# A change to a kernel

A Trainium2 kernel in Tile. Each change is traced through the code before it is run; then its result is given, and at the end why.

## The inputs

From the reference program:

~~~python
D_MODEL = 1024
BATCH = 1
SEQ = 256
DEPTH = 2
D_MLSTM = D_MODEL
N_MLSTM_HEADS = 4
MLSTM_HEAD_DIM = D_MLSTM // N_MLSTM_HEADS
D_CONV = D_MODEL
N_CONV_GROUPS = 8
D_MIX = D_MLSTM + D_CONV
D_IN_PROJ = 2 * D_MLSTM + 2 * D_CONV
MLSTM_CONV_K = 4
CONFORMER_CONV_K = 31
CHUNK = 128
D_FF = 4 * D_MODEL
N_ADA = 6
EPS = 1e-6
DEPTH_2 = 1
MEM_LEN = 256
RMS_EPS = 1e-6
NEG_INF = -1e30
FORCE = 1e6
POOL_WINDOWS = (2, 4, 8, 16)
POOL_GROUPS = len(POOL_WINDOWS)
POOL_GROUP_DIM = D_MODEL // 8
POOL_WIDTH = POOL_GROUPS * POOL_GROUP_DIM
NSA_HEADS = 16
NSA_KV_HEADS = 4
NSA_GROUP = NSA_HEADS // NSA_KV_HEADS
HEAD_DIM = 64
NSA_WIDTH = NSA_HEADS * HEAD_DIM
KV_WIDTH = NSA_KV_HEADS * HEAD_DIM
CMP_LEN = 32
CMP_STRIDE = 16
SEL_BLOCK = 64
N_SELECT = 16
WINDOW = 512
NSA_Q_BLOCK = 64
X_HEADS = 4
X_HEAD_DIM = 128
X_WIDTH = X_HEADS * X_HEAD_DIM
N_BUCKETS = 32
MAX_DISTANCE = 128
PEER_HEADS = 8
N_KEYS = 128
N_EXPERTS = N_KEYS * N_KEYS
PEER_QDIM = 256
PEER_HALF = PEER_QDIM // 2
def setup_inputs(seed=0):
    out = dict(first_inputs(seed))
    for name, value in second_inputs(seed + 1).items():
        if name != "x":
            out[name + "_2"] = value
    return out
def setup_inputs(seed=0):
    import zlib
    import numpy as np
    out = dict(_drawn_inputs(seed))
    spreads = {}
    factors = {'b_conv_m': 5.224,
     'g_mh': 3.716,
     'b_dw': 3.966,
     'g_cn': 2.967,
     'b_cn': 8.0,
     'pe_k_2': 64.0,
     'g_mem_2': 8.0,
     'g_ffn_2': 5.874,
     'rel_bias_2': 3.061,
     'pool_scale_2': 3.895}
    for name, (base, spread) in spreads.items():
        noise = np.random.default_rng([zlib.crc32(name.encode()), seed]).standard_normal(out[name].shape)
        drawn = base * np.exp(spread * noise) if base else spread * noise
        out[name] = __import__('jax').numpy.asarray(drawn.astype(out[name].dtype))
    for name, factor in factors.items():
        out[name] = (out[name] * factor).astype(out[name].dtype)
    return out
~~~

## The kernel

This version passes the check below. Parts that the changes do not touch are left out, as marked.

~~~python
import math
from contextlib import ExitStack
import concourse.bass as bass
import concourse.tile as tile
from concourse import mybir
from concourse._compat import with_exitstack
F32 = mybir.dt.float32
F32R = mybir.dt.float32r
U32 = mybir.dt.uint32
AF = mybir.ActivationFunctionType
OP = mybir.AluOpType
PSUM = bass.MemoryType.PSUM
P = 128
T = 256
D = 1024
KC = 8
L1 = 2
N_B = 101
STORE = 56
EPS = 1e-6
COLS = {}
NCOL = 0
# ... lines 23 to 31 left out
CONST = {}
NCONST = 0
# ... lines 34 to 36 left out
class Stream:
    RAW, HI, LO = 4, 4, 3
    def __init__(self, nc, pool):
        self.nc, self.pool = nc, pool
        self.units = []
        self.n_dma = self.n_hi = self.n_lo = self.n_use = 0
        self.raw, self.hi, self.lo = {}, {}, {}
        self.sub = nc.vector
    def add(self, ap):
        self.units.append(ap)
    def pump(self):
        nc, n = self.nc, len(self.units)
        while True:
            moved = False
            while self.n_dma < n and self.n_dma < self.n_lo + self.RAW:
                t = self.pool.tile([P, KC, P], F32, name="wraw", tag="wraw", bufs=self.RAW)
# ... lines 53 to 57 left out
            if i < self.n_dma and i < self.n_use + self.HI:
                self.hi[i] = self.pool.tile([P, KC, P], F32R, name="whi", tag="whi", bufs=self.HI)
# ... lines 60 to 63 left out
            if i < self.n_hi and i < self.n_use + self.LO:
                self.lo[i] = self.pool.tile([P, KC, P], F32R, name="wlo", tag="wlo", bufs=self.LO)
                self.sub.tensor_tensor(out=self.lo[i], in0=self.raw.pop(i), in1=self.hi[i].bitcast(F32),
                                       op=OP.subtract)
                self.n_lo += 1
                moved = True
            if not moved:
                break
    def next(self):
        self.pump()
        i = self.n_use
        assert i < self.n_lo
        self.n_use += 1
        return self.hi.pop(i), self.lo.pop(i)
@with_exitstack
def build(ctx: ExitStack, tc: tile.TileContext, A, out, stop=None):
    nc = tc.nc
    ctx.enter_context(tc.manual_schedule())
    const = ctx.enter_context(tc.tile_pool(name="const", bufs=1))
    wp = ctx.enter_context(tc.tile_pool(name="wp", bufs=1))
    act = ctx.enter_context(tc.tile_pool(name="act", bufs=11))
    sm = ctx.enter_context(tc.tile_pool(name="sm", bufs=2))
    ps = ctx.enter_context(tc.tile_pool(name="ps", bufs=1, space=PSUM))
    dram = ctx.enter_context(tc.tile_pool(name="dram", bufs=1, space=bass.MemoryType.DRAM))
    b1_stack = ExitStack()
    b1 = b1_stack.enter_context(tc.tile_pool(name="b1", bufs=1))
    def big(name, shape=(P, KC, T), dt=F32):
        return act.tile(list(shape), dt, name=name, tag="act")
    def small(name, n=T, bufs=2):
        return sm.tile([P, n], F32, name=name, tag=name, bufs=bufs)
    def mm_bank():
        return ps.tile([P, 512], F32, name="mm", tag="mm", bufs=2)
    def aux_bank():
        return ps.tile([P, 512], F32, name="aux", tag="aux", bufs=2)
    def acc_bank():
        return ps.tile([P, 512], F32, name="acc", tag="acc", bufs=4)
    mm = nc.tensor.matmul
    sc = nc.scalar
    ve = nc.vector
    cols = const.tile([P, NCOL], F32, name="cols")
    nc.sync.dma_start(cols, A["cols"])
    def col(name, l=None, i=0, n=1):
        o, w = COLS[(name, l)] if l is not None else COLS[name]
        return cols[:, o + i:o + i + n]
    x = const.tile([P, KC, T], F32, name="x")
    nc.sync.dma_start(x, A["xT"])
    cst = const.tile([P, NCONST], F32, name="cst")
    nc.sync.dma_start(cst, A["cst"])
    def cc(name, i=0, n=None):
        o, w = CONST[name]
        return cst[:, o + i:o + i + (n or w)]
    ident = cc("ident")
    eps = const.tile([P, 1], F32, name="eps")
    nc.gpsimd.memset(eps, EPS)
    ones = {}
    for d in (1, 128, 256):
        ones[d] = const.tile([P, P], F32, name=f"ones{d}")
        nc.gpsimd.memset(ones[d], 1.0 / d)
    table = [None]
    def tab(name):
        if table[0] != name:
            sc.preload_act_table_set(name)
            table[0] = name
    LNEXP, SILU, EXP = "natural_log_exp_and_others", "silu_and_others", "exp_and_others"
    pending = []
    def flush():
        while pending:
            pending.pop(0)()
    def split_chunk(src, hi, lo):
        sc.copy(hi, src)
        pending.append(lambda: ve.tensor_tensor(out=lo, in0=src, in1=hi.bitcast(F32), op=OP.subtract))
    later = []
    def run_later():
        while later:
            later.pop(0)()
    bgq, fillq = [], []
    def step(q, n):
        while n > 0 and q:
            try:
                next(q[0])
                n -= 1
            except StopIteration:
                q.pop(0)
    def bg(n):
        step(bgq, n)
    def fill(n):
        step(fillq, n)
    def finish(g):
        for _ in g:
            pass
    ws = Stream(nc, wp)
    def three(o, hi, lo, rhs, start, stop):
        xh, xl = rhs
        mm(o, hi, xh, start=start, stop=False)
        mm(o, hi, xl, start=False, stop=False)
        mm(o, lo, xh, start=False, stop=stop)
    def unit(rhs, o, start, stop):
        flush()
        hi, lo = ws.next()
        for k in range(KC):
            three(o, hi[:, k, :], lo[:, k, :], rhs[k], start and k == 0, stop and k == KC - 1)
            if k == 3:
                run_later()
    def unit_pair(rhs, outs):
        flush()
        w = [ws.next() for _ in outs]
        for k in range(KC):
            for o, (hi, lo) in zip(outs, w):
                three(o, hi[:, k, :], lo[:, k, :], rhs[k], k == 0, k == KC - 1)
            if k == 3:
                run_later()
    def pairs(hi, lo):
        return [(hi[:, k, :], lo[:, k, :]) for k in range(KC)]
    def sum_acc(o, sq, k):
        mm(o[:, :T], ones[1], sq, start=k == 0, stop=k == KC - 1)
    def rstd_of(o):
        r = small("rs_r")
        tab(LNEXP)
        sc.activation(r, o[:, :T], AF.Ln, bias=eps, scale=1.0 / D)
        sc.activation(r, r, AF.Exp, scale=-0.5)
        return r
    def sumsq(src):
        o = aux_bank()
        for k in range(KC):
            q = small("sq", bufs=2)
            sc.activation(q, src[:, k, :], AF.Square)
            sum_acc(o, q, k)
        return o
    def modulated(src, o, scale, shift):
        r = rstd_of(o)
        hi, lo = big("h_h", dt=F32R), big("h_l", dt=F32R)
        for k in range(KC):
            t = small("ta", bufs=3)
            ve.tensor_tensor(out=t, in0=src[:, k, :], in1=r, op=OP.mult)
            h = small("tb", bufs=3)
            sc.activation(h, t, AF.Identity, bias=0.0 if shift is None else shift[:, k:k + 1],
                          scale=scale[:, k:k + 1])
            flush()
            split_chunk(h, hi[:, k, :], lo[:, k, :])
        fill(2)
        return pairs(hi, lo)
    def premod(l, g, isc):
        s = b1.tile([P, KC], F32, name="premod", tag="premod", bufs=2)
        ve.scalar_tensor_tensor(out=s, in0=mods[l][:, isc * 8:isc * 8 + 8], scalar=1.0, in1=col(g, l, n=8),
                                op0=OP.add, op1=OP.mult)
        return s
    def gated(l, g, igt):
        s = b1.tile([P, KC], F32, name="gated", tag="gated", bufs=2)
        ve.tensor_tensor(out=s, in0=mods[l][:, igt * 8:igt * 8 + 8], in1=col(g, l, n=8), op=OP.mult)
        return s
    def evict_y(o, y, k, gcol, so):
        q = small("sq", bufs=2)
        sc.activation(q, o, AF.Square)
        sc.activation(y[:, k, :], o, AF.Identity, scale=gcol[:, k:k + 1])
        sum_acc(so, q, k)
    def residual(y, so):
        r = rstd_of(so)
        fill(2)
        o = aux_bank()
        for k in range(KC):
            t = small("ta", bufs=3)
            ve.tensor_tensor(out=t, in0=y[:, k, :], in1=r, op=OP.mult)
            ve.tensor_tensor(out=x[:, k, :], in0=x[:, k, :], in1=t, op=OP.add)
            q = small("sq", bufs=2)
            sc.activation(q, x[:, k, :], AF.Square)
            sum_acc(o, q, k)
            if k % 2:
                fill(1)
        return o
    tab(SILU)
    csil = const.tile([P, KC], F32, name="csil")
    sc.activation(csil, col("c", n=8), AF.Silu)
    crep = const.tile([P, KC, 32], F32, name="crep")
    ve.tensor_copy(crep, csil[:, :, None].to_broadcast([P, KC, 32]))
    mods = [const.tile([P, 48], F32, name=f"mod{l}") for l in range(L1)]
    def ada(l, third, bank, ahead, eng):
        wt = {}
        def load(kc):
            if kc < KC:
                wt[kc] = big("wada", (P, 4, 512))
                eng.dma_start(wt[kc], A["w_ada"][l, kc * P:(kc + 1) * P, third * 2048:(third + 1) * 2048])
        for kc in range(ahead):
            load(kc)
        yield
        o = bank()
        for kc in range(KC):
            w = wt.pop(kc)
            for g in range(4):
                mm(o[32 * g:32 * g + 32, :], crep[:, kc, :], w[:, g, :], start=kc == 0, stop=kc == KC - 1,
                   tile_position=(0, 32 * g))
            load(kc + ahead)
            yield
        row = b1.tile([P, 512], F32, name="wide", tag="wide", bufs=3)
        sc.copy(row, o)
        yield
        tr = bank()
        for b in range(4):
            nc.tensor.transpose(tr[:, b * P:(b + 1) * P], row[:, b * P:(b + 1) * P], ident)
        m = mods[l][:, third * 16:(third + 1) * 16]
        src = tr.rearrange("p (b g r) -> p g b r", b=4, g=4)[:, :, :, 0]
        ve.tensor_tensor(out=m.rearrange("p (g b) -> p g b", b=4), in0=src,
                         in1=col("b_ada", l, third * 16, 16).rearrange("p (g b) -> p g b", b=4), op=OP.add)
        yield
    rvd = dram.tile([16, 384], F32, name="rvd")
    def bias_rows():
        relx = b1.tile([33, 16], F32, name="relx")
        nc.gpsimd.memset(relx[32:33, :], -1e30)
        nc.sync.dma_start(relx[0:32, :], A["rel"])
        oh = b1.tile([P, 512], F32, name="wide", tag="wide", bufs=3)[0:33, 0:384]
        nc.sync.dma_start(oh, A["buckets"])
        o = aux_bank()
        mm(o[0:16, 0:384], relx, oh, start=True, stop=True)
        rv = b1.tile([P, 512], F32, name="wide", tag="wide", bufs=3)[0:16, 0:384]
        ve.tensor_copy(rv, o[0:16, 0:384])
        nc.gpsimd.dma_start(rvd, rv)
    memo = {}
    def memory_prep():
        mt = big("mem")
        nc.gpsimd.dma_start(mt, A["memT"])
        o = sumsq(mt)
        r = rstd_of(o)
        hi, lo = big("mem_h", dt=F32R), big("mem_l", dt=F32R)
        for k in range(KC):
            t = small("tb", bufs=3)
            ve.scalar_tensor_tensor(out=t, in0=mt[:, k, :], scalar=col("g_mem_2", i=k), in1=r, op0=OP.mult, op1=OP.mult)
            split_chunk(t, hi[:, k, :], lo[:, k, :])
            flush()
        memo["h"] = pairs(hi, lo)
        memo["kv"] = big("mkv", (P, 2, 4, T))
    def memory_keys():
        for c in range(4):
            o = mm_bank()
            hi, lo = ws.next()
            for k in range(KC):
                three(o[:, :T], hi[:, k, :], lo[:, k, :], memo["h"][k], k == 0, k == KC - 1)
                if k % 2:
                    yield
            sc.copy(memo["kv"][:, 0, c, :], o[:, :T])
    def memory_values():
        outs = [mm_bank(), mm_bank()]
        for _ in token_major(memo["h"], outs, 4, 512):
            yield
        for s in range(2):
            sc.copy(memo["kv"][:, 1, 2 * s:2 * s + 2, :].rearrange("p a b -> p (a b)"), outs[s])
    def token_major(rhs, outs, n_units, n):
        per = 1024 // n
        for u in range(n_units):
# ... lines 311 to 313 left out
            for s in range(2):
                for i in range(per):
# ... lines 316 to 322 left out
                    if n == 512 or i % 2:
                        yield
    if stop is None or stop < 2:
        for l in range(L1 if stop is None else stop + 1):
            for u in range(54):
                ws.add(A["wA"][l, u])
            if l == 1 and stop is None:
                for u in range(4):
                    ws.add(A["wB"][u])
            for u in range(54, 118):
                ws.add(A["wA"][l, u])
    if stop is None or stop >= 2:
        for u in range(4 if stop is None else 0, N_B):
            ws.add(A["wB"][u])
        for j in range(STORE):
# ... lines 338 to 342 left out
    cvd = [dram.tile([D, 288], F32, name=f"cvd{l}") for l in range(L1)]
    def layer(l, xo):
        h = modulated(x, xo, premod(l, "g_pre_mix", 1), mods[l][:, 0:8])
        tab(SILU)
        wg = b1.tile([P, 24, 32], F32, name="wg", tag="wg", bufs=1)
# ... lines 348 to 354 left out
        def conv_load(c):
            if c >= KC:
                return
            r = b1.tile([P, 4, 284], F32, name="cwin", tag="cwin", bufs=2)
# ... lines 359 to 363 left out
            t = b1.tile([P, 32, 32], F32, name="ctap", tag="ctap", bufs=2)
# ... lines 365 to 367 left out
        def conv31(c):
            o = aux_bank()
            r, t = win.pop(c)
            for k in range(8):
                for g in range(4):
                    mm(o[32 * g:32 * g + 32, 0:T], t[:, g * 8 + k, :], r[:, g, 4 * k:4 * k + T], start=k == 0,
                       stop=k == 7, tile_position=(0, 32 * g))
                if k % 2:
                    yield
            conv_load(c + 2)
            sc.activation(cv[:, c, :], o[:, 0:T], AF.Identity, bias=col("b_dw", l, c), scale=0.5)
        def conv_norm(c2):
# ... lines 380 to 383 left out
            sq = b1.tile([P, 512], F32, name="wide", tag="wide", bufs=3)
# ... lines 385 to 387 left out
            s2 = b1.tile([P, 512], F32, name="wide", tag="wide", bufs=3)
# ... lines 389 to 393 left out
        for c in range(KC):
# ... lines 395 to 404 left out
            ap = b1.tile([P, 288], F32, name="apad", tag="apad", bufs=2)
# ... lines 406 to 415 left out
        def conv4(c):
            t = small("ta", bufs=3)
            xm = xms.pop(c)
            ve.tensor_scalar(t, xm[:, 0:T], col("w_conv_m", l, c * 4), col("b_conv_m", l, c), op0=OP.mult,
                             op1=OP.add)
            for k in range(1, 4):
                ve.scalar_tensor_tensor(out=t, in0=xm[:, k:k + T], scalar=col("w_conv_m", l, c * 4 + k), in1=t,
                                        op0=OP.mult, op1=OP.add)
            xc = small("tb", bufs=3)
            sc.activation(xc, t, AF.Silu)
            split_chunk(xc, xch[:, c, :], xcl[:, c, :])
        for c in range(KC):
            o = mm_bank()
            unit(h, o[:, :T], True, True)
            xm = xms[c] = b1.tile([P, 3 + T], F32, name="xm", tag="xm", bufs=3)
# ... lines 431 to 437 left out
        hg = b1.tile([P, KC], F32, name="hg", tag="hg", bufs=2)
# ... lines 439 to 455 left out
        vsum = b1.tile([P, 2, 4], F32, name="vsum", tag="vsum", bufs=1)
        for hp in range(2):
# ... lines 458 to 473 left out
        def transpose_v(c2):
            o = aux_bank()
            for j in range(2):
                c = 2 * c2 + j
                for s in range(2):
                    nc.tensor.transpose(o[:, j * T + s * P:j * T + (s + 1) * P],
                                        v[:, s, c // 2, (c % 2) * P:(c % 2 + 1) * P], ident)
            ve.tensor_copy(vT[:, 2 * c2:2 * c2 + 2, :].rearrange("p a b -> p (a b)"), o)
# ... lines 482 to 515 left out
        sc.activation(ft, ft, AF.Exp, scale=-1.0)
        sc.activation(ft, ft, AF.Ln, bias=1.0)
# ... lines 518 to 520 left out
        def scores(hd):
            so = acc_bank()
            ss.append(so)
            for k in range(2):
                kc = hd * 2 + k
                mm(so[:, 0:T], kk[:, kc, 0:P], q[:, kc, :], start=k == 0, stop=k == 1)
            for k in range(2):
                kc = hd * 2 + k
                mm(so[:, T:384], kk[:, kc, P:], q[:, kc, P:], start=k == 0, stop=k == 1)
# ... lines 530 to 540 left out
        negm = b1.tile([P, 512], F32, name="wide", tag="wide", bufs=3)[:, 0:384]
        ve.tensor_scalar(negm[:, 0:T], mx, -1.0, None, op0=OP.mult)
        ve.tensor_scalar(negm[:, T:], mx[:, P:], -1.0, None, op0=OP.mult)
        rc = b1.tile([P, 2, 4], F32, name="rc", tag="rc", bufs=1)
        ve.tensor_copy(rc, rT[:, 0:T].rearrange("p (s h r) -> p s h r", s=2, h=4)[:, :, :, 0])
        ve.tensor_tensor(out=emt, in0=bcum, in1=mx, op=OP.add)
        nv = b1.tile([P, 2, 4], F32, name="nv", tag="nv", bufs=1)
# ... lines 548 to 550 left out
        def weights(hd):
            wb = mm_bank()
            mm(wb[:, 0:384], cc("sel_b", hd * P, P), negm, start=True, stop=True)
            w = b1.tile([P, 384], F32, name="mw", tag="mw", bufs=2)
            tab(LNEXP)
            sc.activation(w[:, 0:T], wb[:, 0:T], AF.Exp, bias=rc[:, 0, hd:hd + 1])
            sc.activation(w[:, T:], wb[:, T:384], AF.Exp, bias=rc[:, 1, hd:hd + 1])
            for o in (0, T):
                nc.gpsimd.affine_select(w[:, o:o + P], w[:, o:o + P], pattern=[[1, P]], compare_op=OP.is_ge,
                                        fill=0.0, base=0, channel_multiplier=-1)
            wts.append(w)
        weights(0)
        sc.activation(emt, emt, AF.Exp, scale=-1.0)
        den = aux_bank()
        nsb = big("nsb")
        for hd in range(4):
            for s in range(2):
                ve.tensor_scalar(v[:, s, hd, :], v[:, s, hd, :], nv[:, s, hd:hd + 1], None, op0=OP.add)
            sw = b1.tile([P, 384], F32, name="msw", tag="msw", bufs=2)
            ve.scalar_tensor_tensor(out=sw, in0=ss[hd][:, 0:384], scalar=1.0 / 16, in1=wts[hd], op0=OP.mult,
                                    op1=OP.mult)
            if hd < 3:
                weights(hd + 1)
            bg(1)
            no = acc_bank()
            for e in range(2):
                mm(no[:, e * T:(e + 1) * T], v[:, 0, hd, e * P:(e + 1) * P], sw[:, 0:T], start=True, stop=False)
# ... lines 578 to 582 left out
            sq = b1.tile([P, 512], F32, name="wide", tag="wide", bufs=3)
            sc.activation(sq, no, AF.Square)
            ve.tensor_tensor(out=nsb[:, 2 * hd:2 * hd + 2, :], in0=no.rearrange("p (a b) -> p a b", a=2),
                             in1=sz[:, 2 * hd:2 * hd + 2, :], op=OP.mult)
            for e in range(2):
                mm(den[32 * hd:32 * hd + 32, T:], ones[256][:, 0:32], sq[:, e * T:(e + 1) * T], start=e == 0,
                   stop=e == 1, tile_position=(0, 32 * hd))
        dd, vv = rows[:, 0, :], rows[:, 1, :]
        sc.activation(dd, den[:, 0:T], AF.Abs)
        ve.tensor_tensor(out=dd, in0=dd, in1=emt, op=OP.max)
        ve.scalar_tensor_tensor(out=dd, in0=dd, scalar=EPS, in1=dd, op0=OP.mult, op1=OP.mult)
        ve.tensor_tensor(out=vv, in0=den[:, T:], in1=dd, op=OP.add)
# ... lines 595 to 597 left out
        sc.activation(vv, vv, AF.Exp, scale=-0.5)
        bg(4)
        hmh, hml = big("hm_h", dt=F32R), big("hm_l", dt=F32R)
        for hd in range(4):
            o = acc_bank()
            mm(o[:, 0:T], cc("sel_b", hd * P, P), vv, start=True, stop=True)
            for e in range(2):
                c = hd * 2 + e
                ve.tensor_tensor(out=nsb[:, c, :], in0=nsb[:, c, :], in1=o[:, 0:T], op=OP.mult)
                flush()
                split_chunk(nsb[:, c, :], hmh[:, c, :], hml[:, c, :])
            bg(1)
        bg(10000)
        ah, al = big("a_h", dt=F32R), big("a_l", dt=F32R)
        hm = pairs(hmh, hml)
        accs = [acc_bank() for _ in range(4)]
        yo = [accs[m // 2][:, (m % 2) * T:(m % 2 + 1) * T] for m in range(KC)]
        tab(SILU)
        for m in range(KC):
            unit(hm, yo[m], m % 2 == 0, False)
            sc.activation(cv[:, m, :], cv[:, m, :], AF.Silu, bias=col("b_cn", l, m), scale=col("g_cn", l, m))
            split_chunk(cv[:, m, :], ah[:, m, :], al[:, m, :])
        if l == 0:
            fillq.append(ada(1, 0, mm_bank, 4, nc.gpsimd))
            fill(1)
        elif stop is None:
            memory_prep()
            fillq.append(memory_keys())
        gc = gated(l, "g_post_mix", 2)
        y = big("y")
        so = aux_bank()
        for m in range(KC):
            unit(pairs(ah, al), yo[m], False, m % 2 == 1)
            if m % 2:
                evict_y(yo[m - 1], y, m - 1, gc, so)
                evict_y(yo[m], y, m, gc, so)
        xo = residual(y, so)
        h = modulated(x, xo, premod(l, "g_pre_mlp", 4), mods[l][:, 24:32])
        fill(1000)
        accs = [acc_bank() for _ in range(4)]
        yo = [accs[m // 2][:, (m % 2) * T:(m % 2 + 1) * T] for m in range(KC)]
        gc = gated(l, "g_post_mlp", 5)
        so = None
        fs = []
        def square(c, o, fh, fl):
            r = small("ta", bufs=3)
            sc.activation(r, o, AF.Relu)
            f = small("tb", bufs=3)
            sc.activation(f, r, AF.Square)
            split_chunk(f, fh[:, c, :], fl[:, c, :])
        for kg in range(4):
            fh, fl = big("f_h", dt=F32R), big("f_l", dt=F32R)
            for c in range(KC):
                if kg == 0 and c < 2:
                    if c == 0:
                        o2 = [mm_bank()[:, :T] for _ in range(2)]
# ... lines 654 to 659 left out
            if kg == 3:
                y = big("y")
                so = aux_bank()
                if l == 0:
                    fillq.append(ada(1, 1, mm_bank, 4, nc.gpsimd))
                    fill(1)
                elif stop is None:
                    fillq.append(memory_values())
            for m in range(KC):
                unit(pairs(fh, fl), yo[m], kg == 0 and m % 2 == 0, kg == 3 and m % 2 == 1)
                if kg == 3 and m % 2:
                    evict_y(yo[m - 1], y, m - 1, gc, so)
                    evict_y(yo[m], y, m, gc, so)
        return residual(y, so)
    bias_rows()
    if stop is None or stop < 2:
        finish(ada(0, 0, mm_bank, 8, nc.sync))
        xo = sumsq(x)
        for l in range(L1):
            xo = layer(l, xo)
# ... lines 680 to 682 left out
    else:
        xo = sumsq(x)
    b1_stack.close()
    if stop is not None and stop < 2:
        nc.sync.dma_start(out, x)
        return
    if stop is not None:
        memory_prep()
        finish(memory_keys())
        finish(memory_values())
    wk_stack = ctx.enter_context(ExitStack())
    wk = wk_stack.enter_context(tc.tile_pool(name="wk", bufs=1))
    wcmp = big("wcmp", (P, 2, 16, 64))
    nc.sync.dma_start(wcmp, A["wcmp"])
    pe = wk.tile([P, 2, 16], F32, name="pe")
    nc.sync.dma_start(pe, A["pe"])
    wgrp = wk.tile([P, 4, P], F32, name="wgrp")
# ... lines 700 to 702 left out
    for g2 in range(2):
        tz = big("tz", (P, KC, T))
        nc.sync.dma_start(tz, bass.AP(tensor=src.tensor, offset=src.offset + g2 * 8 * 384,
                                      ap=[[1, P], [384, 8], [1, T]]))
        tzs.append(tz)
    kcz = wk.tile([P, 4, 32], F32, name="kcz")
    nc.gpsimd.memset(kcz, 0.0)
    vcx = wk.tile([P, 2, 4, 32], F32, name="vcx")
    nc.gpsimd.memset(vcx, 0.0)
    vcr = wk.tile([P, 4, 4, 64], F32, name="vcr")
    nc.gpsimd.memset(vcr, 0.0)
    tcm = wk.tile([P, 2, 16, 32], F32, name="tcm")
    nc.gpsimd.memset(tcm, -1e30)
    up = wk.tile([P, 16 + T], F32, name="up")
# ... lines 717 to 722 left out
    def tokens(i, outs):
        tok = wk.tile([P, 4, T], F32, name="tok", tag="st", bufs=2)
# ... lines 725 to 729 left out
        blk = wk.tile([P, 16, 4, 15], F32, name="blk", tag="pt", bufs=2)
# ... lines 731 to 735 left out
    def compress(i, blk):
        o = aux_bank()
        for l in range(16):
            for hf in range(2):
# ... lines 740 to 748 left out
    def spread_vc():
        tr = aux_bank()
        for gp in range(2):
            nc.tensor.transpose(tr[:, gp * P:(gp + 1) * P], vcx[:, gp].rearrange("p a b -> p (a b)"), ident)
        for r in range(4):
            b = slice(32 * r, 32 * r + 32)
            ve.tensor_copy(vcr[b, r].rearrange("p a b -> p (a b)"), tr[b, 0:T])
# ... lines 756 to 763 left out
    bgs = wk.tile([P, 2, 3, 16], F32, name="bgs")
# ... lines 765 to 768 left out
    def spread_gates():
        tr = aux_bank()
        for t in range(2):
            nc.tensor.transpose(tr[:, t * P:(t + 1) * P], bgT[:, t * P:(t + 1) * P], ident)
        ve.tensor_scalar(bgs.rearrange("p t b h -> p t (b h)"),
                         tr[:, 0:T].rearrange("p (t n) -> p t n", t=2)[:, :, 0:48], 1.0, 0.5, op0=OP.add,
                         op1=OP.mult)
        ve.tensor_scalar(bgs[:, 0, 0, :], bgs[:, 0, 0, :], cc("has"), None, op0=OP.mult)
# ... lines 777 to 790 left out
    pct = wk.tile([P, 4, T], F32, name="pct")
    def cmp_steps(g):
# ... lines 793 to 803 left out
        p = wk.tile([P, 2, 4, 32], F32, name="pc", tag="pc", bufs=2)
# ... lines 805 to 807 left out
        m = wk.tile([P, 2, 4], F32, name="cm", tag="cm", bufs=2)
# ... lines 809 to 823 left out
    def cmp_all():
        gens = [cmp_steps(g) for g in range(4)]
        for n in range(7):
            for g in range(3, -1, -1):
                if 0 <= n - g < 4:
                    next(gens[g])
            yield
# ... lines 831 to 846 left out
    def cross():
# ... lines 848 to 851 left out
        def c1(t, h2):
            if h2 == 0:
                ps_[t] = (wk.tile([P, 4, T], F32, name="xp", tag="st", bufs=2),
                          wk.tile([P, 4], F32, name="xm4", tag="xm4", bufs=2),
                          wk.tile([P, 4], F32, name="xf4", tag="xf4", bufs=2))
# ... lines 857 to 868 left out
        def c2(t):
            p, m, f = ps_[t]
            ve.reciprocal(f, f)
            for hd in range(4):
                ve.tensor_scalar(p[:, hd, :], p[:, hd, :], f[:, hd:hd + 1], None, op0=OP.mult)
        def c3(t, h2):
            p = ps_[t][0]
            tr = aux_bank()
            for j in range(2):
                for mb in range(2):
                    nc.tensor.transpose(tr[:, (j * 2 + mb) * P:(j * 2 + mb + 1) * P],
                                        p[:, 2 * h2 + j, mb * P:(mb + 1) * P], ident)
            sc.copy(pt[:, 2 * h2:2 * h2 + 2, :, t * P:(t + 1) * P].rearrange("p a b t -> p (a b) t"),
                    tr.rearrange("p (a t) -> p a t", a=4))
        def c4(hd):
            o = aux_bank()
            for mb in range(2):
                vv = mkv[:, 1].rearrange("p a b -> p (a b)")[:, mb * 512 + hd * P:mb * 512 + (hd + 1) * P]
                mm(o[:, 0:T], vv, pt[:, hd, mb, :], start=mb == 0, stop=mb == 1)
            split_chunk(o[:, 0:T], xo2[0][:, 0, hd, :], xo2[0][:, 1, hd, :])
# ... lines 889 to 909 left out
    vt = wk.tile([P, 2, 2, T], F32, name="vt")
    for br in range(2):
# ... lines 912 to 915 left out
        for s in range(2):
            sc.copy(vt[:, br, s, :], vo[s][:, :T])
        bg(2)
    def att_scores(u):
        g, tch, rp = u
        gp = g // 2
        ns = T if tch else P
        st = wk.tile([P, 2, 2, ns], F32, name="st", tag="st", bufs=2)
        for i in range(2):
            hd = g * 4 + rp * 2 + i
            o = acc_bank()
            rhs = kz[:, g, :].rearrange("p (b s) -> p b s", b=2)[:, :, 0:ns]
            mm(o[:, 0:2 * ns], q[:, gp * 4 + rp * 2 + i, tch * P:(tch + 1) * P], rhs, start=True, stop=True)
            tz = tzs[hd // 8][:, hd % 8, ns - 1::-1]
            ve.tensor_tensor(out=st[:, i], in0=o[:, 0:2 * ns].rearrange("p (b s) -> p b s", b=2),
                             in1=tz[:, None, :].to_broadcast([P, 2, ns]), op=OP.add)
        s4 = st.rearrange("p i b s -> p (i b) s")
        m = wk.tile([P, 2, 2], F32, name="sm4", tag="sm4", bufs=3)
        m4 = m.rearrange("p i b -> p (i b)")
        ve.tensor_reduce(m4, s4, axis=mybir.AxisListType.X, op=OP.max, negate=True)
        f = wk.tile([P, 2, 2], F32, name="sf4", tag="sf4", bufs=3)
        f4 = f.rearrange("p i b -> p (i b)")
        for n in range(4):
            sc.activation(s4[:, n, :], s4[:, n, :], AF.Exp, bias=m4[:, n:n + 1], accum_out=f4[:, n:n + 1])
        return st, f
    def att_scale(u, st, f):
        g, tch, rp = u
        s4 = st.rearrange("p i b s -> p (i b) s")
        f4 = f.rearrange("p i b -> p (i b)")
        ve.reciprocal(f4, f4)
        hd = g * 4 + rp * 2
        ve.tensor_tensor(out=f, in0=f, in1=bgs[:, tch, 1:3, hd:hd + 2].rearrange("p b h -> p h b"), op=OP.mult)
        for n in range(4):
            ve.tensor_scalar(s4[:, n, :], s4[:, n, :], f4[:, n:n + 1], None, op0=OP.mult)
    def att_transpose(u, st):
        g, tch, rp = u
        nb = 2 if tch else 1
        pt = wk.tile([P, 2 * nb, 2, P], F32, name="pt", tag="pt", bufs=2)
        for b2 in range(nb):
            tr = aux_bank()
            for j in range(2):
                br, sb = (b2, j) if nb == 2 else (j, 0)
                for i in range(2):
                    nc.tensor.transpose(tr[:, (j * 2 + i) * P:(j * 2 + i + 1) * P], st[:, i, br, sb * P:(sb + 1) * P],
                                        ident)
            sc.copy(pt[:, 2 * b2:2 * b2 + 2].rearrange("p a i t -> p (a i t)"), tr)
        return pt
    onhl = []
    def att_values(u, pt):
        g, tch, rp = u
        nb = 2 if tch else 1
        gp, hf = g // 2, g % 2
        r = slice(64 * hf, 64 * hf + 64)
        o = aux_bank()
        for n in range(2 * nb):
            br, sb = (n // 2, n % 2) if nb == 2 else (n, 0)
            mm(o[r, 0:T], vt[:, br, sb, g * 64:(g + 1) * 64], pt[:, n].rearrange("p i t -> p (i t)"), start=n == 0,
               stop=False, tile_position=(0, 64 * hf))
        for i in range(2):
            mm(o[r, i * P:(i + 1) * P], vcr[:, rp * 2 + i, g, :], pct[:, g, tch * P:(tch + 1) * P], start=False,
               stop=i == 1, tile_position=(0, 64 * hf))
        c = gp * 4 + rp * 2
        o2 = o[r, 0:T].rearrange("p (i t) -> p i t", i=2)
        split_chunk(o2, onhl[0][r, c:c + 2, tch * P:(tch + 1) * P], onhl[1][r, c:c + 2, tch * P:(tch + 1) * P])
    def attention():
        onhl.extend((big("on_h", dt=F32R), big("on_l", dt=F32R)))
        us = [(g, tch, rp) for g in range(4) for rp in range(2) for tch in (1, 0)]
        n = len(us)
        sts, pts = {}, {}
        for i in range(n + 2):
            if 0 <= i - 1 < n:
                att_scale(us[i - 1], *sts[i - 1])
            if i < n:
                sts[i] = att_scores(us[i])
            yield
            if 0 <= i - 1 < n:
                pts[i - 1] = att_transpose(us[i - 1], sts.pop(i - 1)[0])
            if 0 <= i - 2 < n:
                att_values(us[i - 2], pts.pop(i - 2))
            yield
    pl2 = big("pl_hl", (P, 2, 4, T), F32R)
    plh, pll = pl2[:, 0], pl2[:, 1]
    def pool_mix(g, pl):
        o = mm_bank()
        mm(o[:, :T], wgrp[:, g, :], pl, start=True, stop=True)
        t = small("tb", bufs=3)
        sc.activation(t, o[:, :T], AF.Copy, scale=col("pool_scale_2", i=g))
        split_chunk(t, plh[:, g, :], pll[:, g, :])
    for g in range(4):
# ... lines 1005 to 1009 left out
        d = 1
        while d < w:
            b = small("pa", 16 + T, bufs=2)
            ve.tensor_tensor(out=b[:, d:], in0=a[:, d:], in1=a[:, 0:16 + T - d], op=OP.add)
            nc.gpsimd.memset(b[:, 0:d], 0.0)
            a = b
            d *= 2
        pl = small("ta", bufs=3)
        ve.scalar_tensor_tensor(out=pl, in0=a[:, 16:], scalar=1.0 / w, in1=up[:, 16:], op0=OP.mult,
                                op1=OP.subtract)
        ve.tensor_tensor(out=pl[:, 0:16], in0=a[:, 16:32], in1=cc("rcnt", g * 16, 16), op=OP.mult)
        ve.tensor_tensor(out=pl[:, 0:16], in0=pl[:, 0:16], in1=up[:, 16:32], op=OP.subtract)
        later.append(lambda g=g, pl=pl: pool_mix(g, pl))
        bg(2)
    bg(1000)
    bgq.append(attention())
    mg = big("mg")
    def merge(br, c, y):
        o = mm_bank()
        unit(h, o[:, :T], True, True)
        sg = small("sg")
        sc.activation(sg, o[:, :T], AF.Tanh, scale=0.5)
        bg(1)
        o = mm_bank()
        flush()
        y(o[:, :T], c)
        if br == 0:
            ve.scalar_tensor_tensor(out=mg[:, c, :], in0=sg, scalar=1.0, in1=o[:, :T], op0=OP.add, op1=OP.mult)
        else:
            t = small("ta", bufs=3)
            ve.scalar_tensor_tensor(out=t, in0=sg, scalar=1.0, in1=o[:, :T], op0=OP.add, op1=OP.mult)
            ve.tensor_tensor(out=mg[:, c, :], in0=mg[:, c, :], in1=t, op=OP.add)
    half = {}
    def y_half(rh, rl, key):
        def f(o, c):
            if c % 2 == 0:
                half[key] = ws.next()
            hi, lo = half[key]
            for k in range(4):
                n = (c % 2) * 4 + k
                three(o, hi[:, n, :], lo[:, n, :], (rh[:, k, :], rl[:, k, :]), k == 0, k == 3)
        return f
# ... lines 1052 to 1064 left out
    def project(c, o):
        ve.scalar_tensor_tensor(out=x[:, c, :], in0=o[:, :T], scalar=0.5, in1=x[:, c, :], op0=OP.mult, op1=OP.add)
        sq = small("sq", bufs=2)
        sc.activation(sq, x[:, c, :], AF.Square)
        later.append(lambda: sum_acc(xo, sq, c))
# ... lines 1070 to 1084 left out
    pp = ctx.enter_context(tc.tile_pool(name="pp", bufs=1))
    h = modulated(x, xo, col("g_ffn_2", n=8), None)
    sk = big("sk", (P, 16, P))
    nc.sync.dma_start(sk, A["sk"])
    iota = pp.tile([P, P], F32, name="iota")
    nc.gpsimd.iota(iota, pattern=[[1, P]], base=0, channel_multiplier=0, allow_small_or_imprecise_dtypes=True)
    sv = pp.tile([P, 2, 16, 16], F32, name="sv")
    iu = pp.tile([P, 2, 16, 16], U32, name="iu")
    icol, jcol, gcol = [pp.tile([P, T], F32, name=n) for n in ("icol", "jcol", "gcol")]
    def top16(src, val, idx):
        w = pp.tile([P, T], F32, name="tk", tag="tk", bufs=2)[:, 0:src.shape[-1]]
        ve.max(val[:, 0:8], src)
        ve.max_index(idx[:, 0:8], val[:, 0:8], src)
        ve.match_replace(w, val[:, 0:8], src, -3e38)
        ve.max(val[:, 8:16], w)
        ve.max_index(idx[:, 8:16], val[:, 8:16], w)
    def keys(grp, t, bank):
        for i in range(4):
            hp = grp * 4 + i
            top16(bank[:, i * P:(i + 1) * P], sv[:, t, hp, :], iu[:, t, hp, :])
            yield
    def route(t):
        X = mybir.AxisListType.X
        fi = pp.tile([P, 16, 16], F32, name="fi", tag="fi", bufs=1)
        ve.tensor_copy(fi, iu[:, t])
        cand = pp.tile([P, 8, 16, 16], F32, name="cand", tag="st8", bufs=2)
        s2 = sv[:, t].rearrange("p (h s) k -> p h s k", s=2)
        f2 = fi.rearrange("p (h s) k -> p h s k", s=2)
        ve.tensor_tensor(out=cand, in0=s2[:, :, 0, :, None].to_broadcast([P, 8, 16, 16]),
                         in1=s2[:, :, 1, None, :].to_broadcast([P, 8, 16, 16]), op=OP.add)
        best = pp.tile([P, 8, 16], F32, name="best", tag="best", bufs=1)
        pos = pp.tile([P, 2, 8, 16], U32, name="pos", tag="pos", bufs=1)
        yield
        for hd in range(8):
            top16(cand[:, hd].rearrange("p a b -> p (a b)"), best[:, hd, :], pos[:, 0, hd, :])
            yield
        ve.tensor_scalar(pos[:, 1], pos[:, 0], 15, None, op0=OP.bitwise_and)
        ve.tensor_scalar(pos[:, 0], pos[:, 0], 4, None, op0=OP.logical_shift_right)
        pf = pp.tile([P, 2, 8, 16], F32, name="pf", tag="pf", bufs=1)
        ve.tensor_copy(pf, pos)
        top = pp.tile([P, 8], F32, name="top", tag="top", bufs=1)
        ve.tensor_copy(top, best[:, :, 0])
        ve.tensor_tensor(out=best, in0=best, in1=top[:, :, None].to_broadcast([P, 8, 16]), op=OP.subtract)
        sc.activation(best, best, AF.Exp)
        sm8 = pp.tile([P, 8], F32, name="sm8", tag="sm8", bufs=1)
        ve.tensor_reduce(sm8, best, axis=X, op=OP.add)
        ve.reciprocal(sm8, sm8)
        ve.tensor_tensor(out=best, in0=best, in1=sm8[:, :, None].to_broadcast([P, 8, 16]), op=OP.mult)
        yield
        dst = [best.rearrange("p h k -> p (h k)")]
        for s in range(2):
            eq = pp.tile([P, 8, 16, 16], F32, name="eq", tag="st8", bufs=2)
            ve.tensor_tensor(out=eq.rearrange("p h k a -> p (h k) a"),
                             in0=pf[:, s].rearrange("p h k -> p (h k)")[:, :, None].to_broadcast([P, P, 16]),
                             in1=iota[:, None, 0:16].to_broadcast([P, P, 16]), op=OP.is_equal)
            yield
            ve.tensor_tensor(out=eq, in0=eq, in1=f2[:, :, s, None, :].to_broadcast([P, 8, 16, 16]), op=OP.mult)
            yield
            ids = pf[:, s].rearrange("p h k -> p (h k)")
            ve.tensor_reduce(ids, eq.rearrange("p h k a -> p (h k) a"), axis=X, op=OP.add)
            dst.append(ids)
            yield
        tr = aux_bank()
        for n, d in enumerate(dst):
            nc.tensor.transpose(tr[:, n * P:(n + 1) * P], d, ident)
        for n, d in enumerate((gcol, icol, jcol)):
            ve.tensor_copy(d[:, t * P:(t + 1) * P], tr[:, n * P:(n + 1) * P])
        yield
    NB = 4
    NBG = 2
    wd = dram.tile([16, P, P * 16], F32, name="wd")
    def onehots(b):
        oa = pp.tile([P, NB, P], F32, name="oa", tag="oa", bufs=2)
        ob = pp.tile([P, NB, P], F32, name="ob", tag="ob", bufs=2)
        for i in range(NB):
            t = b * NB + i
            ve.tensor_scalar(oa[:, i, :], iota, icol[:, t:t + 1], None, op0=OP.is_equal)
            ve.tensor_scalar(ob[:, i, :], iota, jcol[:, t:t + 1], gcol[:, t:t + 1], op0=OP.is_equal, op1=OP.mult)
        return oa, ob
    def weights():
        nxt = onehots(0)
        stg = None
        for b in range(T // NB):
            oa, ob = nxt
            if b + 1 < T // NB:
                nxt = onehots(b + 1)
            o = aux_bank()
            for i in range(NB):
                mm(o[:, i * P:(i + 1) * P], oa[:, i, :], ob[:, i, :], start=True, stop=True)
            if b % 4 == 0:
                stg = pp.tile([P, P, 16], F32, name="stg", tag="st8", bufs=2)
            sc.copy(stg[:, :, (b % 4) * NB:(b % 4 + 1) * NB], o.rearrange("p (t j) -> p j t", t=NB))
            if b % 4 == 3:
                sc.dma_start(wd[b // 4, :, :], stg.rearrange("p j t -> p (j t)"))
            yield
    ws.sub = nc.gpsimd
    gens = []
    for grp in range(4):
        while len(gens) > 2 and not all(g.gi_frame is None for g in gens[:-2]):
            bg(1)
        banks = [acc_bank(), acc_bank()]
        for i in range(4):
            hp = grp * 4 + i
            o = mm_bank()
            unit(h, o[:, :T], True, True)
            qc = small("ta", bufs=3)
            sc.copy(qc, o[:, :T])
            for t in range(2):
                mm(banks[t][:, i * P:(i + 1) * P], qc[:, t * P:(t + 1) * P], sk[:, hp, :], start=True, stop=True)
            bg(2)
        for t in range(2):
            g = keys(grp, t, banks[t])
            gens.append(g)
            bgq.append(g)
    for t in range(2):
        bgq.append(route(t))
    bgq.append(weights())
    store = [big(f"store{i}") for i in range(STORE // 8)]
    def slot(j):
        j %= STORE
        return store[j // 8][:, j % 8, :]
    def u_unit(j):
        o = mm_bank()
        unit(h, o[:, :T], True, True)
        return o
    for j in range(STORE):
        o = u_unit(j)
        sc.activation(slot(j), o[:, :T], AF.Gelu)
        bg(NBG)
    bg(10000)
    ws.sub = nc.vector
    wts = {}
    def load_w(jb):
        w = big("wt", (P, 16, 8, 16))
        nc.sync.dma_start(w.rearrange("p g j t -> p g (j t)"),
                          wd[:, :, jb * 128:(jb + 1) * 128].rearrange("g p n -> p g n"))
        wts[jb] = w
    def weighted(j):
        if j % 8 == 0:
            if j == 0:
                load_w(0)
            if j // 8 + 1 < 16:
                load_w(j // 8 + 1)
        w = wts[j // 8][:, :, j % 8, :]
        g = small("ta", bufs=3)
        ve.tensor_tensor(out=g.rearrange("p (a b) -> p a b", a=16), in0=slot(j).rearrange("p (a b) -> p a b", a=16),
                         in1=w, op=OP.mult)
        return g
    def split(g):
        gh = pp.tile([P, T], F32R, name="gh", tag="gh", bufs=2)
        gl = pp.tile([P, T], F32R, name="gl", tag="gl", bufs=2)
        split_chunk(g, gh, gl)
        flush()
        return gh, gl
    accs = [acc_bank() for _ in range(4)]
    yo = [accs[m // 2][:, (m % 2) * T:(m % 2 + 1) * T] for m in range(KC)]
    nxt = split(weighted(0))
    for j in range(P):
# ... lines 1243 to 1247 left out
        hi, lo = ws.next()
        if g is not None:
            nxt = split(g)
        for c in range(KC):
            mm(yo[c], hi[:, c, :], gh, start=j == 0 and c % 2 == 0, stop=False)
            mm(yo[c], lo[:, c, :], gh, start=False, stop=False)
            mm(yo[c], hi[:, c, :], gl, start=False, stop=j == P - 1 and c % 2 == 1)
    xo = aux_bank()
    for c in range(KC):
        ve.tensor_tensor(out=x[:, c, :], in0=x[:, c, :], in1=yo[c], op=OP.add)
        sq = small("sq", bufs=2)
# ... lines 1259 to 1266 left out
def layout(inp):
    import numpy as np
    f = {k: np.asarray(v) for k, v in inp.items()}
    def colmat(v, w):
        return v.reshape(w, P).T
    def actT(v):
        return v.reshape(T, KC, P).transpose(2, 1, 0)
    cols = np.zeros((P, NCOL), np.float32)
    def put(name, l, a):
        o, w = COLS[(name, l)] if l is not None else COLS[name]
        cols[:, o:o + w] = a
# ... lines 1278 to 1293 left out
    def putc(name, a):
        o, w = CONST[name]
        cst[:, o:o + w] = a
# ... lines 1297 to 1303 left out
    def tiles(w):
        K, M = w.shape
        return w.reshape(K // P, P, M // P, P).transpose(2, 1, 0, 3)
# ... lines 1307 to 1331 left out
    def kvc(i):
        return w2[:, o_kv + 256 * i:o_kv + 256 * (i + 1)]
    def rows(w, n):
        return w.reshape(w.shape[0] * n // 1024 // P, 1024 // n, P, n).transpose(0, 2, 1, 3).reshape(-1, P, KC, P)
    def halves(w):
        t = tiles(w)
        return t.reshape(4, 2, P, 4, P).transpose(0, 2, 1, 3, 4).reshape(4, P, KC, P)
# ... lines 1339 to 1374 left out
def kernel(**inputs):
# ... lines 1376 to 1380 left out
    aps = {n: nc.dram_tensor(n, a.shape, mybir.dt.from_np(a.dtype), kind="ExternalInput").ap()
           for n, a in arrays.items()}
    out = nc.dram_tensor("out", (P, KC, T), F32, kind="ExternalOutput").ap()
# ... lines 1384 to 1388 left out
~~~

## The check

Each version is built for the chip and then run in the instruction-level simulator with its race detector on. The run must end, and the outputs must be finite and agree with the reference within bounds. A version can fail by a data race, a semaphore race, a deadlock, NaN or inf, wrong values, a read of memory that it has not written, or a refusal by the build. The simulator fills memory that was never written with NaN and refuses most reads of bytes that still belong to an earlier tile. Tile gives a tile its slot at its first write; tiles of one tag take their slots in the order in which the code first writes them, while other ready work may be reordered; a deadlock over slots is found when the kernel is built.

## Change 1, to the kernel above

~~~diff
--- before.py
+++ after.py
@@ -96,7 +96,8 @@
     def aux_bank():
         return ps.tile([P, 512], F32, name="aux", tag="aux", bufs=2)
     def acc_bank():
-        return ps.tile([P, 512], F32, name="acc", tag="acc", bufs=4)
+        import sys
+        return ps.tile([P, 512], F32, name=f"acc{sys._getframe(1).f_lineno}", tag="acc", bufs=4)
     mm = nc.tensor.matmul
     sc = nc.scalar
     ve = nc.vector
@@ -215,8 +216,9 @@
         q = small("sq", bufs=2)
         sc.activation(q, o, AF.Square)
         sc.activation(y[:, k, :], o, AF.Identity, scale=gcol[:, k:k + 1])
-        sum_acc(so, q, k)
+        later.append(lambda: sum_acc(so, q, k))
     def residual(y, so):
+        run_later()
         r = rstd_of(so)
         fill(2)
         o = aux_bank()
@@ -280,16 +282,28 @@
     def memory_prep():
         mt = big("mem")
         nc.gpsimd.dma_start(mt, A["memT"])
-        o = sumsq(mt)
+        yield
+        o = aux_bank()
+        for k in range(KC):
+            q = small("sq", bufs=2)
+            sc.activation(q, mt[:, k, :], AF.Square)
+            later.append(lambda q=q, k=k: sum_acc(o, q, k))
+            if k % 2:
+                yield
+        run_later()
         r = rstd_of(o)
         hi, lo = big("mem_h", dt=F32R), big("mem_l", dt=F32R)
+        yield
         for k in range(KC):
             t = small("tb", bufs=3)
             ve.scalar_tensor_tensor(out=t, in0=mt[:, k, :], scalar=col("g_mem_2", i=k), in1=r, op0=OP.mult, op1=OP.mult)
+            flush()
             split_chunk(t, hi[:, k, :], lo[:, k, :])
-            flush()
+            if k % 2:
+                yield
         memo["h"] = pairs(hi, lo)
         memo["kv"] = big("mkv", (P, 2, 4, T))
+        yield
     def memory_keys():
         for c in range(4):
             o = mm_bank()
@@ -613,24 +627,28 @@
         accs = [acc_bank() for _ in range(4)]
         yo = [accs[m // 2][:, (m % 2) * T:(m % 2 + 1) * T] for m in range(KC)]
         tab(SILU)
+        if l == 1 and stop is None:
+            bgq.append(memory_prep())
         for m in range(KC):
             unit(hm, yo[m], m % 2 == 0, False)
             sc.activation(cv[:, m, :], cv[:, m, :], AF.Silu, bias=col("b_cn", l, m), scale=col("g_cn", l, m))
             split_chunk(cv[:, m, :], ah[:, m, :], al[:, m, :])
+            bg(1)
         if l == 0:
             fillq.append(ada(1, 0, mm_bank, 4, nc.gpsimd))
             fill(1)
         elif stop is None:
-            memory_prep()
             fillq.append(memory_keys())
         gc = gated(l, "g_post_mix", 2)
         y = big("y")
         so = aux_bank()
         for m in range(KC):
             unit(pairs(ah, al), yo[m], False, m % 2 == 1)
+            bg(1)
             if m % 2:
                 evict_y(yo[m - 1], y, m - 1, gc, so)
                 evict_y(yo[m], y, m, gc, so)
+        bg(1000)
         xo = residual(y, so)
         h = modulated(x, xo, premod(l, "g_pre_mlp", 4), mods[l][:, 24:32])
         fill(1000)
@@ -687,7 +705,8 @@
         nc.sync.dma_start(out, x)
         return
     if stop is not None:
-        memory_prep()
+        finish(memory_prep())
+        flush()
         finish(memory_keys())
         finish(memory_values())
     wk_stack = ctx.enter_context(ExitStack())
@@ -966,7 +985,7 @@
         nb = 2 if tch else 1
         gp, hf = g // 2, g % 2
         r = slice(64 * hf, 64 * hf + 64)
-        o = aux_bank()
+        o = acc_bank()
         for n in range(2 * nb):
             br, sb = (n // 2, n % 2) if nb == 2 else (n, 0)
             mm(o[r, 0:T], vt[:, br, sb, g * 64:(g + 1) * 64], pt[:, n].rearrange("p i t -> p (i t)"), start=n == 0,
@@ -988,10 +1007,10 @@
             if i < n:
                 sts[i] = att_scores(us[i])
             yield
+            if 0 <= i - 2 < n:
+                att_values(us[i - 2], pts.pop(i - 2))
             if 0 <= i - 1 < n:
                 pts[i - 1] = att_transpose(us[i - 1], sts.pop(i - 1)[0])
-            if 0 <= i - 2 < n:
-                att_values(us[i - 2], pts.pop(i - 2))
             yield
     pl2 = big("pl_hl", (P, 2, 4, T), F32R)
     plh, pll = pl2[:, 0], pl2[:, 1]
@@ -1180,7 +1199,7 @@
     ws.sub = nc.gpsimd
     gens = []
     for grp in range(4):
-        while len(gens) > 2 and not all(g.gi_frame is None for g in gens[:-2]):
+        while any(g.gi_frame is not None for g in gens[:max(0, 2 * grp - 2)]):
             bg(1)
         banks = [acc_bank(), acc_bank()]
         for i in range(4):
@@ -1189,16 +1208,18 @@
             unit(h, o[:, :T], True, True)
             qc = small("ta", bufs=3)
             sc.copy(qc, o[:, :T])
+            def score(i=i, hp=hp, qc=qc):
+                for t in range(2):
+                    mm(banks[t][:, i * P:(i + 1) * P], qc[:, t * P:(t + 1) * P], sk[:, hp, :], start=True, stop=True)
+            later.append(score)
+            bg(2)
+        def select(grp=grp, banks=banks):
             for t in range(2):
-                mm(banks[t][:, i * P:(i + 1) * P], qc[:, t * P:(t + 1) * P], sk[:, hp, :], start=True, stop=True)
-            bg(2)
-        for t in range(2):
-            g = keys(grp, t, banks[t])
-            gens.append(g)
-            bgq.append(g)
-    for t in range(2):
-        bgq.append(route(t))
-    bgq.append(weights())
+                g = keys(grp, t, banks[t])
+                gens.append(g)
+                bgq.append(g)
+        later.append(select)
+    later.append(lambda: bgq.extend([route(0), route(1), weights()]))
     store = [big(f"store{i}") for i in range(STORE // 8)]
     def slot(j):
         j %= STORE
~~~

### Trace

1. The hunks in order:
 - `acc_bank`: the tile name gains a line number. Tag "acc" and `bufs=4` stay.
 - `evict_y`/`residual`: the `sum_acc` into `so` goes on `later`, and `residual` drains `later` first (tag "sq", 2 slots; one aux bank).
 - `memory_prep` becomes a generator with deferred sums (tags act, sq, tb, rs_r, aux).
 - `layer`: `memory_prep()` goes on `bgq`, with `bg(1)` per unit and `bg(1000)` before `residual`.
 - The `stop` path calls `finish(memory_prep())` and then `flush()`.
 - `att_values` takes an acc bank instead of aux, and now runs before `att_transpose` in the step.
 - Query loop: a new while condition; `score` and `select` are deferred through `later`; route/weights are queued from `later`.

2. `acc_bank`. `tag="acc"` fixes the slots and `name` is only a label, so nothing moves.

3. `evict_y`. Could the deferred lambda see a later `q` or `k`? Both are locals of one call to `evict_y`, and `so` is its parameter, so each closure has its own. Slots: m=1 queues k=0 and k=1, which is two "sq" tiles. The unit for m=2 runs `run_later()` at k==3, and only m=3 evicts again. The last pair (k=6,7) is issued by `run_later()` at the head of `residual`, before `rstd_of(so)`. The sums stay in order, k==0 first with `start`, and no slot is demanded while its reader is unissued.

4. `memory_prep` on `bgq`, l=1. `bg(10000)` emptied the queue earlier. First loop:
 - m=0 issues the DMA; m=1 squares chunks 0,1; m=2 chunks 2,3; m=3 chunks 4,5; m=4 chunks 6,7.
 - Each pair is summed at k==3 of the following unit, before the next pair is written, so two "sq" slots suffice.
 - m=5 makes `r`; m=6 and m=7 split chunks 0 to 3.

 In the second loop m=0 and m=1 split chunks 4 to 7, m=2 sets `memo`, and m=3 ends the generator. `memory_keys` is put on `fillq` before `memo` exists, but the next `fill` is in `residual`, after `bg(1000)`. The last pending subtract is issued by the `flush()` of the unit for m=2.

5. Does `tab(LNEXP)` at m=5 spoil the Silu of m=6 and m=7? The Trainium skill's ScalarE page states that a compiler pass puts a load before every activation needing one. The kernel already mixes `AF.Exp` from `route` with `AF.Gelu` in the store loop, with no `tab` between. The cost is table loads, not values.

6. Act slots around this: `cv`, `hmh`, `hml`, `ah`, `al`, `mt`, `mem_h`, `mem_l` and `y` make nine at most from the printed lines, against 11. The aux banks are memory's `o`, then `so`, and `o` is read by `rstd_of` at m=5 of the first loop, before `so` is written.

7. The `stop` path: `finish` would queue eight "sq" readers with no unit between, against two slots. That branch needs `stop is not None`. The default is None; the caller's lines in `kernel` are left out, so nothing rests on it.

8. `att_values` in an acc bank. Per step pair the acc tiles are two score banks and one `o`. The subtract that reads `o` waits in `pending`; `att_values` runs in the `bg(1)` after `merge`, and the `unit` of the next `merge` calls `flush()` first, so there `o` is released before the next step. With four slots that leaves room. `pts.pop(i - 2)` precedes the assignment of `pts[i - 1]`, different keys, and tag "pt" has two slots. Parts of `cross` are left out. No fault appears here.

9. The while condition. grp=0 and 1: the slice is `gens[:0]`, no wait. grp=2: `gens[:2]`, group 0's two generators, already queued by a `select` run in group 1. grp=3: `gens[:4]`, and `select` for group 1 ran in group 2's first unit. Unfinished generators are on `bgq`, so `bg(1)` advances them and the loop ends.

10. `score`: are its captured names the right ones when it runs? The signature is `def score(i=i, hp=hp, qc=qc)`, so `banks` is not bound and is looked up in `build` at call time. `select(grp=grp, banks=banks)` does bind it. Trips for grp=0:
 - i=0: unit, then `later=[score0]`. The unit of i=1 runs it with `banks` still group 0's, columns 0:128.
 - i=1 and i=2 likewise, run in the units of i=2 and i=3: columns 128:256 and 256:384.
 - i=3: unit, `later=[score3]`, `bg(2)`, then `later=[score3, select0]`.

 Does anything drain `later` before grp=1? `bg` only steps generators, and `keys`, the sort queued here, does not call `run_later`; the while test is on an empty slice. So grp=1 executes `banks = [acc_bank(), acc_bank()]` first, and its first `unit` then calls `run_later()` at k==3.

11. Following that: `score3`, with hp=3, writes `banks[t][:, 384:512]` of group 1's two tiles. Next `select0` queues `keys(0, t, ...)` with group 0's tiles. Its fourth trip is `top16(bank[:, 384:512], sv[:, t, 3, :], ...)`, so `ve.max` reads 128 columns of a group 0 tile that no instruction wrote. Only columns 0:384 were written. The bank's earlier occupants were attention tiles, so those columns hold an earlier tile's bytes or unwritten memory. No other line writes them: group 1's own i=3 score goes, late again, to group 2's banks.

12. The same slip recurs for groups 1 and 2. Group 3's last score runs in the first `u_unit` with `banks` still group 3's, so it is right. The tail lambda follows `select3` in `later`, so route comes after the keys. Tag "ta" has three slots and each `qc` is read by the following unit.

13. Weighing: the earlier hunks close. The deciding fault is the late-bound `banks`; it is fixed by Python order, so it occurs on every schedule. It is met first as a read of never-written columns of group 0's acc tiles, before any wrong expert choice could reach the output. The forecast is a refusal on that read, with NaN or wrong values only as lesser alternatives.

Verdict before the run: it reads memory that it has not written, or goes out of bounds (chance of passing: 3 in 100).

### Result

The version read memory that it had not written, or went out of bounds.

~~~text
RuntimeError: Attempt to read data for psum tensor acc1204_14428 (id: 484) accessed memory that's potentially conflicting with
  - acc945_13357 (line 100, id: 444)
~~~

## Trying a fix

Step 10 of the trace found it: `score` leaves `banks` unbound. `acc1204_14428` comes from `banks = [acc_bank(), acc_bank()]`, and `acc945_13357` (line 100, in `acc_bank`) is an `att_scores` bank whose bytes remain in the columns that group's last score should have written.

~~~diff
--- before.py
+++ after.py
@@ -1209,5 +1209,5 @@
             qc = small("ta", bufs=3)
             sc.copy(qc, o[:, :T])
-            def score(i=i, hp=hp, qc=qc):
+            def score(i=i, hp=hp, qc=qc, banks=banks):
                 for t in range(2):
                     mm(banks[t][:, i * P:(i + 1) * P], qc[:, t * P:(t + 1) * P], sk[:, hp, :], start=True, stop=True)
~~~

Each deferred score now writes the two banks of its own group, so all 512 columns are written before `select` queues the sorts. Acc demand stays at two groups of two banks against four slots, because the while test finishes the sorts of the group two back first. The build already passed its slot analysis. What could still fail is a value error in an earlier deferred part, hidden until the final comparison; none shows in the printed lines. Chance of passing: 92 in 100.

The patched version passed the check.

The run confirms that binding `banks` in `score` removes the refusal and gives passing values; the patched version was not run on a chip. The patch cures the fault and keeps every deferral. Calling `run_later()` before the `banks` line would also mend it by the code (not run), but the last score of groups 0, 1 and 2 would then no longer be deferred into the next unit. No run tested the change's other hunks alone, so none of them is proven singly.

## Why change 1 failed

A free name in a Python closure is looked up when the closure runs, while a default argument is fixed at the `def`. That rule decides the case, and it comes from the language and the printed code; the refusal of bytes that still belong to an earlier tile comes from the check. Before the change the `mm` ran in the loop, ahead of the next `banks = [acc_bank(), acc_bank()]`. A chip would be harmed (not run): head slot 3 would rank stale columns (attention scores, in the bank that the message names), and slots 7 and 11 the previous group's scores.

The trace in hindsight. Steps 10 and 11 decided it, and both hold. Step 11 left the old contents as "an earlier tile's bytes or unwritten memory"; the message settles this as an earlier tile. What step 7 noted, eight queued "sq" readers against two slots when `stop` is set, remains in the patched version; that path is not shown to have run, so whether it would fail is open. The pass, build included, answers the openings left in steps 6 and 8: act slots and acc use beside the unprinted part of `cross`. Step 6's count of nine rests on printed lines alone.

To carry over. When an immediate call is deferred as a closure inside a loop, check each free name it uses for rebinding before the queue is drained, above all for the last trip, whose closure runs in the next group.
